# A change to a kernel

A Trainium2 kernel in raw Bass. Each change is traced through the code before it is run; then its result is given, and at the end why.

## The inputs

From the reference program:

~~~python
D_MODEL = 2048
BATCH = 1
SEQ = 1024
DEPTH = 1
D_MIX = D_MODEL
D_CONV = D_MIX // 2
CONV_GROUPS = 8
CONV_WIDTH = 31
D_SSD = D_MIX - D_CONV
SSD_HEAD_DIM = 64
SSD_HEADS = D_SSD // SSD_HEAD_DIM
SSD_GROUPS = 2
SSD_STATE = 128
SSD_CONV_WIDTH = 4
SSD_CHUNK = 128
SSD_XBC = D_SSD + 2 * SSD_GROUPS * SSD_STATE
D_IN_TOTAL = 2 * D_CONV + D_SSD + SSD_XBC + SSD_HEADS
N_EXPERTS = 32
N_EXPERT_GROUPS = 8
EXPERTS_PER_GROUP = N_EXPERTS // N_EXPERT_GROUPS
TOP_K = 2
D_EXPERT = 512
MOE_BLOCK = 128
EPS = 1e-6
kernel_name = "hymba_conformer_ssd_grouped_moe_adaln"
_drawn_inputs = setup_inputs
def setup_inputs(seed: int = 0) -> dict:
    key = jax.random.key(seed)
    ks = jax.random.split(key, 26)
    f32 = jnp.float32
    n = lambda k, s, sc: jax.random.normal(k, s, f32) * sc
    gn = SSD_GROUPS * SSD_STATE
    dt0 = jnp.exp(jax.random.uniform(ks[13], (DEPTH, SSD_HEADS), f32)
                  * (np.log(0.1) - np.log(1e-3)) + np.log(1e-3))
    return {
        "x": n(ks[0], (BATCH, SEQ, D_MODEL), 1.0),
        "c": n(ks[1], (BATCH, D_MODEL), 1.0),
        "w_mod": n(ks[2], (DEPTH, D_MODEL, 6 * D_MODEL), 0.5 * D_MODEL ** -0.5),
        "b_mod": n(ks[3], (DEPTH, 6 * D_MODEL), 0.02),
        "norm1_w": 1.0 + n(ks[4], (DEPTH, D_MODEL), 0.02),
        "w_in": n(ks[5], (DEPTH, D_MODEL, D_IN_TOTAL), D_MODEL ** -0.5),
        "conv_dw_w": n(ks[6], (DEPTH, CONV_WIDTH, D_CONV), CONV_WIDTH ** -0.5),
        "conv_dw_b": n(ks[7], (DEPTH, D_CONV), 0.02),
        "conv_ln_w": 1.0 + n(ks[8], (DEPTH, D_CONV), 0.02),
        "conv_ln_b": n(ks[9], (DEPTH, D_CONV), 0.02),
        "ssd_conv_w": n(ks[10], (DEPTH, SSD_CONV_WIDTH, SSD_XBC), SSD_CONV_WIDTH ** -0.5),
        "ssd_conv_b": n(ks[11], (DEPTH, SSD_XBC), 0.02),
        "a_log": jnp.log(jax.random.uniform(ks[12], (DEPTH, SSD_HEADS), f32, 1.0, 16.0)),
        "dt_bias": dt0 + jnp.log(-jnp.expm1(-dt0)),
        "d_skip": 1.0 + n(ks[14], (DEPTH, SSD_HEADS), 0.02),
        "ssd_norm_w": 1.0 + n(ks[15], (DEPTH, D_SSD), 0.02),
        "w_out": n(ks[16], (DEPTH, D_MIX, D_MODEL), D_MIX ** -0.5),
        "norm2_w": 1.0 + n(ks[17], (DEPTH, D_MODEL), 0.02),
        "w_router": n(ks[18], (D_MODEL, N_EXPERTS), D_MODEL ** -0.5),
        "router_bias": n(ks[19], (N_EXPERTS,), 0.01),
        "w_gate": n(ks[20], (DEPTH, N_EXPERTS, D_MODEL, D_EXPERT), D_MODEL ** -0.5),
        "w_up": n(ks[21], (DEPTH, N_EXPERTS, D_MODEL, D_EXPERT), D_MODEL ** -0.5),
        "w_down": n(ks[22], (DEPTH, N_EXPERTS, D_EXPERT, D_MODEL), D_EXPERT ** -0.5),
        "final_norm_w": 1.0 + n(ks[23], (D_MODEL,), 0.02),
    }
def setup_inputs(seed=0):
    import zlib
    import numpy as np
    out = dict(_drawn_inputs(seed))
    spreads = {}
    factors = {'norm1_w': 3.723,
     'conv_dw_b': 13.842,
     'conv_ln_w': 21.635,
     'conv_ln_b': 23.286,
     'ssd_conv_b': 10.229,
     'd_skip': 51.264,
     'ssd_norm_w': 18.681,
     'final_norm_w': 8.13,
     'norm2_w': 4.422}
    for name, (base, spread) in spreads.items():
        noise = np.random.default_rng([zlib.crc32(name.encode()), seed]).standard_normal(out[name].shape)
        drawn = base * np.exp(spread * noise) if base else spread * noise
        out[name] = __import__('jax').numpy.asarray(drawn.astype(out[name].dtype))
    for name, factor in factors.items():
        out[name] = (out[name] * factor).astype(out[name].dtype)
    return out
~~~

## The kernel

This version passes the check below. Parts that the changes do not touch are left out, as marked.

~~~python
from contextlib import ExitStack
import numpy as np
import concourse.bass as bass
from concourse import mybir
F32 = mybir.dt.float32
U32 = mybir.dt.uint32
I32 = mybir.dt.int32
F32R = mybir.dt.float32r
ALU = mybir.AluOpType
ACT = mybir.ActivationFunctionType
X = mybir.AxisListType.X
ds = bass.ds
P = 128
D = 2048
KT = D // P
SEQ = 1024
TT = SEQ // P
DC = 1024
DS = 1024
CT = DC // P
TAPS = 31
STAPS = 4
XBC = DS + 4 * P
XT = XBC // P
H = 16
HD = 64
COL_G, COL_Z, COL_XBC, COL_DT = DC, 2 * DC, 2 * DC + DS, 2 * DC + DS + XBC
E = 32
G = 8
FE = 512
# ... lines 31 to 37 left out
V_TAP, V_CB, V_LNW, V_LNB, V_STAP, V_SB, V_SNW, V_D, NV = 0, 31, 32, 33, 34, 38, 39, 40, 41
class Order:
    def __init__(self, eng, sem, base=0):
        self.eng, self.sem, self.base, self.n = eng, sem, base, 0
    def __call__(self, ins):
        self.n += 1
        ins.then_inc(self.sem, 1)
        self.eng.wait_ge(self.sem, self.base + self.n)
def hybrid_layer(nc, x, c, w_mod, b_mod, norm1_w, w_in, conv_dw_w, conv_dw_b, conv_ln_w, conv_ln_b,
# ... lines 47 to 49 left out
    w_mod, w_in, w_out = w_mod[0], w_in[0], w_out[0]
# ... lines 51 to 65 left out
    def sem(name):
        assert name not in sems
        sems[name] = nc.alloc_semaphore(name=name)
        return sems[name]
# ... lines 70 to 73 left out
    def sb(stack, name, shape, dt=F32):
        return stack.enter_context(nc.sbuf_tensor(name, shape, dt))
    def row_of(v):
        return v.rearrange("(a n) -> a n", a=1) if len(v.shape) == 1 else v
    def bcast(v, n):
        return row_of(v).broadcast_to((P, n))
    with top:
        ps = top.enter_context(nc.psum_tensor("ps", [P, 8 * 512], F32))
        ident = sb(top, "ident", [P, P])
        ones = sb(top, "ones", [P, P])
# ... lines 84 to 86 left out
        epsc = sb(top, "epsc", [P, 1])
        vecs = sb(top, "vecs", [P, XT, NV])
        dtt = sb(top, "dtt", [P, TT, H])
        da = sb(top, "da", [P, TT, H])
        gw = sb(top, "gw", [P, TT, 2])
        ssqp = sb(top, "ssqp", [P, TT, 4])
        cact = sb(top, "cact", [P, KT])
        ph01 = ExitStack()
        h_at = nc.sbuf_base
        hT = sb(ph01, "hT", [P, KT, SEQ])
# ... lines 97 to 128 stand in the diff
                    pool.memset(ident[:], 0.0).then_inc(s_const, 1)
                    pool.memset(ones[:], 1.0).then_inc(s_const, 1)
                    pool.memset(mean[:], 1.0 / P).then_inc(s_const, 1)
                    pool.memset(tri[:], 1.0).then_inc(s_const, 1)
                    pool.memset(tris[:], 1.0).then_inc(s_const, 1)
                    pool.memset(epsc[:], EPS).then_inc(s_const, 1)
                    pool.memset(vecs[:], 0.0).then_inc(s_const, 1)
                    pool.wait_ge(s_const, 7)
                    pool.affine_select(out=ident[:], in_=ident[:], compare_op=ALU.not_equal, fill=1.0,
                                       base=0, pattern=[[-1, P]], channel_multiplier=1).then_inc(s_const, 1)
                    pool.affine_select(out=tri[:], in_=tri[:], compare_op=ALU.is_ge, fill=0.0,
# ... lines 140 to 304 stand in the diff
                    pool.wait_ge(s_wu[0], 2 * (NA + NB))
                    pool.tensor_copy(wdh, wdt).then_inc(s_wdr, 1)
# ... lines 307 to 312 stand in the diff
                    s = k % 3
                    act.wait_ge(s_w[s], 32 * it + 16 * (k // 3) + 16)
                    act.wait_ge(s_wu[s], 2 * it + k // 3)
                    act.activation(wih[:, s, :, :], wraw_i[:, s, :, :], ACT.Copy).then_inc(s_wr, 1)
                def split_w(dve, k, it):
                    s = k % 3
# ... lines 319 to 332 stand in the diff
                                                     x_[:, t, 512 * h:512 * h + 512],
                                                     start=(t == 0 and n == 0), stop=(t == KT - 1 and n == 2))
                        last.then_inc(s_wu[s], 1)
                def stat(pe, src, done):
                    for h in range(2):
                        last = pe.matmul(ps[:, 3072 + 512 * h:3584 + 512 * h], mean[:], src[:, 512 * h:512 * h + 512],
                                         start=True, stop=True)
                    last.then_inc(done, 1)
                def pe_mean(pe, n):
                    pe.wait_ge(s_conv, n)
                    pe.wait_ge(s_sd, n - 1)
                    stat(pe, acc, s_mean)
                def pe_var(pe, n):
                    pe.wait_ge(s_sq, n)
# ... lines 347 to 354 stand in the diff
                        pe.wait_ge(s_u, it)
                        proj(pe, 1, it)
                        pe_mean(pe, it)
                        pe.wait_ge(s_z, it)
                        proj(pe, 2, it, halves=(0,))
                        pe_var(pe, it)
# ... lines 361 to 364 left out
                    with pe.Fori(1, NB) as it:
                        for r in range(3):
                            pe.wait_ge(s_pad, 3 * it - 2 + r)
# ... lines 368 to 389 left out
                def act_finish(act, n, tile):
                    act.wait_ge(s_nrm, n)
                    act.activation(sq[:], dd[:], ACT.Silu, scale=vecs[:, tile, V_LNW:V_LNW + 1].rearrange("p a b -> p (a b)"),
                                   bias=vecs[:, tile, V_LNB:V_LNB + 1].rearrange("p a b -> p (a b)")).then_inc(s_y, 1)
# ... lines 394 to 409 left out
                def load_mod(act, row):
                    if row < 2 * KT:
                        b, t, m = row // KT, row % KT, row % 4
                        if row >= 4:
                            act.wait_ge(s_wm2u[m], row // 4)
                        act.dma_start(mslot[m], wm2_v[:, t, b * 1024 + 2 * D:(b + 1) * 1024 + 2 * D]).then_inc(s_wm2[m], 16)
                def store_mod(act, b):
                    act.wait_ge(s_wm2u[3], (b + 1) * (KT // 4))
                    act.dma_start(modp_d[b, :, :], macc2[:]).then_inc(s_ms, 16)
                def act_xbc(act, r, it):
                    n = 3 * it + r
                    act.wait_ge(s_cb, n + 1)
                    act.wait_ge(s_xs, 16 * n)
                    act.activation(sg[:], acc[:], ACT.Silu).then_inc(s_xo, 1)
                    act.wait_ge(s_xo, n + 1)
# ... lines 425 to 435 stand in the diff
                        if not first:
                            act_square(act, n)
                        round_w(act, 1, it + 1)
                        if not first:
                            act_sd(act, n)
                        round_w(act, 2, it + 1)
                        act_z(act, it)
                        if not first:
                            act_finish(act, n, ds(it - 1, 1))
                        round_w(act, 3, it + 1)
                        if last:
                            act_pad(act, 0, 0)
                        else:
# ... lines 449 to 458 stand in the diff
                    conv_step(NA - 1, last=True)
                    act.wait_ge(s_zs, 16 * NA)
                    round_w(act, 0, NA + 1)
                    act_square(act, NA)
                    round_w(act, 1, NA + 1)
                    act_sd(act, NA)
                    act_finish(act, NA, ds(NA - 1, 1))
                    act.dma_start(wdt, wi_v[:, :, COL_DT:COL_DT + H], allow_slow_non_contiguous=True).then_inc(s_dtl, 16)
                    act.wait_ge(s_ys, 16 * NA)
# ... lines 468 to 528 left out
                def dve_taps(dve, order, it, k0, k1):
                    for k in range(k0, k1):
# ... lines 531 to 535 left out
                        ins = dve.scalar_tensor_tensor(out=acc[:], in0=u[:, k:k + SEQ], scalar=vcur[:, V_TAP + k:V_TAP + k + 1],
# ... lines 537 to 558 left out
                def dve_mod(dve, row):
# ... lines 560 to 563 left out
                    if t == 0:
                        ins = dve.tensor_scalar(macc2[:], mslot[s], cact[:, t:t + 1], None, ALU.mult)
                    else:
                        ins = dve.scalar_tensor_tensor(out=macc2[:], in0=mslot[s], scalar=cact[:, t:t + 1],
# ... lines 568 to 570 left out
                def dve_xbc(dve, order, r, it):
                    n = 3 * it + r
                    dve.wait_ge(s_pad, n + 1)
                    dve.wait_ge(s_xo, n)
                    order(dve.tensor_scalar(acc[:], xpad[:, 0:SEQ], vcur3[:, r, V_STAP:V_STAP + 1],
                                            vcur3[:, r, V_SB:V_SB + 1], ALU.mult, ALU.add))
                    for k in range(1, STAPS):
                        ins = dve.scalar_tensor_tensor(out=acc[:], in0=xpad[:, k:k + SEQ],
                                                       scalar=vcur3[:, r, V_STAP + k:V_STAP + k + 1],
                                                       in1=acc[:], op0=ALU.mult, op1=ALU.add)
                        if k < STAPS - 1:
                            order(ins)
                    ins.then_inc(s_cb, 1)
                    dve.wait_ge(s_cb, n + 1)
# ... lines 585 to 609 stand in the diff
                        order = Order(dve, o_p1, it * per_it - (per_it - first))
                        dve_conv(dve, order, it)
                        assert order.n == per_it
                    order = Order(dve, o_p1, first + (NA - 1) * per_it)
                    split_w(dve, 0, NA + 1)
                    dve_centre(dve, NA)
# ... lines 616 to 672 left out
        with ExitStack() as st:
# ... lines 674 to 697 left out
            s_xdd, s_dx, s_sp, s_hst = (sem("xdd_ready"), sem("dx_ready"),
# ... lines 699 to 703 left out
            def col(a, j):
# ... lines 705 to 707 left out
            def half(a, g):
                return a[:, 8 * g:8 * g + 8, :]
            with nc.Block() as block:
                @block.sync
                def _(sp):
                    def load(j, b):
                        cols = ds(j * P, P) if not isinstance(j, int) else slice(j * P, (j + 1) * P)
                        sp.dma_start(xc[:, b, :, :], xbc_d[:, :, cols].rearrange("a p n -> p a n")).then_inc(s_ch[b], 16)
                        sp.dma_start(zc[:, b, :, :], zs_d[:, :, cols].rearrange("a p n -> p a n")).then_inc(s_ch[b], 16)
# ... lines 717 to 746 left out
                def pe_outputs(pe, j):
                    pe.wait_ge(s_hst, j)
                    for g in range(2):
                        pe.wait_ge(s_ops[g], j + 1)
                        pe.wait_ge(s_ce[g], j + 1)
                        for h in range(8 * g, 8 * g + 8):
                            q = h // 2
                            dst = ps[:, h * P:(h + 1) * P]
# ... lines 755 to 938 left out
            tmp = sb(st, "tmp", [P, 512])
# ... lines 940 to 959 left out
                def _(sp):
                    for q in range(2):
                        sp.dma_start(slot3[:, q, :], modp_d[q, :, :]).then_inc(s_mp, 16)
                    sp.dma_start(g1row[:], bcast(b_mod[:, 2 * D:3 * D], D)).then_inc(s_mp, 16)
                    with sp.Fori(0, 4) as n:
                        for i, k in enumerate(KORD):
                            sp.lower_val((n * 512 + k * (P * D)) * 4)
                            sp.wait_ge(s_wos[i % 2], 8 * n + max(0, i // 2 - 1))
                            sp.dma_start(wraw_o[:, i % 4, :], wo_v[:, k, ds(n * 512, 512)]).then_inc(s_wo[i % 4], 16)
# ... lines 969 to 1104 left out
            rows = sb(st, "rows", [P, 2, D])
# ... lines 1106 to 1157 left out
                def _(pool):
                    with pool.Fori(0, TT // 2) as i:
                        for b in range(2):
                            pool.lower_val((2 * i + b) * (P * D * 4))
                            pool.wait_ge(s_h2, 2 * i + b + 1)
                            pool.dma_start(h2_d[ds((2 * i + b) * P, P), :], h2c[:, b, :]).then_inc(s_h2s[b], 16)
                    for b in range(2):
                        pool.wait_ge(s_h2s[b], 16 * (TT // 2))
# ... lines 1166 to 1218 left out
        NP, NRAW, NSPL = 12, 6, 4
# ... lines 1220 to 1269 left out
                def _(sp):
                    sp.dma_start(biasr[:], row_of(router_bias).broadcast_to((P, E))).then_inc(s_bi, 16)
                    load_piece(sp, 0, GATE, 0, 0)
                    for m in range(NRAW - 1):
                        load_piece(sp, 0, *STREAM[m], m + 1)
                    sp.wait_ge(s_tab, 1)
                    sp.dma_start(items_d[:, :], itab[:]).then_inc(s_its, 16)
                    sp.dma_start(nitems_d[:, :], nit[0:1, :]).then_inc(s_its, 16)
                    sp.wait_ge(s_its, 32)
                @block.gpsimd
                def _(pool):
                    pool.iota(i128[:], [[1, P]], base=0, channel_multiplier=0).then_inc(s_io, 1)
                    pool.iota(ip[:], [[0, 1]], base=0, channel_multiplier=1).then_inc(s_io, 1)
                    pool.iota(iid[:], [[P, TT], [SEQ, 2]], base=1, channel_multiplier=1).then_inc(s_io, 1)
# ... lines 1284 to 1408 left out
        with ExitStack() as st:
# ... lines 1410 to 1431 left out
            BANK_G, BANK_U, BANK_D, BANK_H, BANK_X = 0, 512, 1024, 3072, 3584
# ... lines 1433 to 1572 left out
                def round_w(act, i, m, last=False):
                    act.wait_ge(s_we[raw(m)], 16 * raw_turn(i, m) + 16)
                    if not (isinstance(i, int) and spl_turn(i, m) == 0):
                        act.wait_ge(s_wu[spl(m)], spl_turn(i, m, last))
                    act.activation(whi[:, spl(m), :], wraw[:, raw(m), :], ACT.Copy).then_inc(s_whi, 1)
# ... lines 1578 to 1619 left out
                def split_w(dve, i, m, last=False):
                    dve.wait_ge(s_whi, i * NP + m + 2 - int(last and m > NEXT_GATE))
                    dve.tensor_tensor(wlo[:, spl(m), :], wraw[:, raw(m), :], whi[:, spl(m), :].bitcast(F32),
                                      ALU.subtract).then_inc(s_wsp[raw(m)], 1)
# ... lines 1624 to 1754 left out
~~~

## The check

Each version is built for the chip and then run in the instruction-level simulator with its race detector on. The run must end, and the outputs must be finite and agree with the reference within bounds. A version can fail by a data race, a semaphore race, a deadlock, NaN or inf, wrong values, a read of memory that it has not written, or a refusal by the build. The simulator fills memory that was never written with NaN and refuses most reads of bytes that still belong to an earlier tile.

## Change 1, to the kernel above

~~~diff
--- before.py
+++ after.py
@@ -97,32 +97,138 @@
         hl = nc.alloc_sbuf_tensor_at("hl", [P, KT, SEQ], F32R, offset=h_at)
         sh1 = sb(ph01, "sh1", [P, KT])
         sc1 = sb(ph01, "sc1", [P, KT])
-        s_const = sem("const_ready")
+        NA, NB = CT, XT // 3
+        ROWS, AHEAD = 3, 4
         with ExitStack() as st:
-            xin = sb(st, "xin", [P, 2, D])
-            junk = sb(st, "junk", [P, D])
-            xn = sb(st, "xn", [P, D])
+            hh_at = nc.sbuf_base
+            hh = sb(st, "hh", [P, KT, SEQ], F32R)
+            wraw_i = sb(st, "wraw_i", [P, 3, 8, P])
+            wih = sb(st, "wih", [P, 3, 8, P], F32R)
+            wil = sb(st, "wil", [P, 3, 8, P], F32R)
+            slot_at = nc.sbuf_base
+            wm2 = sb(st, "wm2", [P, 2, 1024])
+            macc2 = sb(st, "macc2", [P, 1024])
+            sg = sb(st, "sg", [P, SEQ])
+            sq_at = nc.sbuf_base
+            sq = sb(st, "sq", [P, SEQ])
+            acc_at = nc.sbuf_base
+            acc = sb(st, "acc", [P, SEQ])
+            dd = sb(st, "dd", [P, SEQ])
+            u_at = nc.sbuf_base
+            u = sb(st, "u", [P, TAPS - 1 + SEQ])
+            xpad = sb(st, "xpad", [P, STAPS - 1 + SEQ])
+            colv = sb(st, "colv", [P, 3, KT])
+            ccol = sb(st, "ccol", [P, KT])
             ssq = sb(st, "ssq", [P, TT])
             std = sb(st, "std", [P, TT])
             rstd = sb(st, "rstd", [P, TT])
-            wm = sb(st, "wm", [P, 4, 2 * D])
-            macc = sb(st, "macc", [P, 2 * D])
-            ccol = sb(st, "ccol", [P, KT])
-            bcol = sb(st, "bcol", [P, 2, KT])
-            n1col = sb(st, "n1col", [P, KT])
-            vrow = sb(st, "vrow", [V_D, XBC])
             dsk = sb(st, "dsk", [P, H])
-            s_col, s_vrow, s_vz = sem("columns_loaded"), sem("vrow_loaded"), sem("vrow_zeroed")
+            xin = nc.alloc_sbuf_tensor_at("xin", [P, TT, D], F32, offset=hh_at)
+            wmA = nc.alloc_sbuf_tensor_at("wmA", [P, 4, 1024], F32, offset=slot_at)
+            wmB = nc.alloc_sbuf_tensor_at("wmB", [P, 4, 1024], F32, offset=hh_at + 8 * SEQ * 4)
+            maccA = nc.alloc_sbuf_tensor_at("maccA", [P, 2, 1024], F32, offset=u_at)
+            maccB = nc.alloc_sbuf_tensor_at("maccB", [P, 2, 1024], F32, offset=hh_at + 14 * SEQ * 4)
+            junk = nc.alloc_sbuf_tensor_at("junk", [P, D], mybir.dt.bfloat16, offset=sq_at)
+            vrow = nc.alloc_sbuf_tensor_at("vrow", [V_D, XBC], F32, offset=acc_at)
+            mrow = nc.alloc_sbuf_tensor_at("mrow", [3 * KT, P], F32, offset=acc_at + XBC * 4)
+            htmp = (acc, dd, sq)
+            vcur = sb(st, "vcur", [P, NV])
+            vcur3 = sb(st, "vcur3", [P, 3, NV])
+            wdh = wih[:, 0, 0:2, :].rearrange("p a (t h) -> p (a t) h", h=H)
+            wdl = wil[:, 0, 0:2, :].rearrange("p a (t h) -> p (a t) h", h=H)
+            wdt = dd[:, 5 * TT * H:5 * TT * H + KT * H].rearrange("p (t h) -> p t h", h=H)
+            dtb = sb(st, "dtb", [P, H])
+            acol = sb(st, "acol", [P, H])
+            s_const = sem("const_ready")
+            s_cl, s_ml3, s_vrow, s_vz = sem("c_loaded"), sem("mod_rows_loaded"), sem("vrow_loaded"), sem("vrow_zeroed")
             s_cact = sem("c_activated")
-            s_x = [sem(f"x_loaded{b}") for b in range(2)]
-            s_wm = [sem(f"wmod_loaded{q}") for q in range(4)]
-            s_wmfree = [sem(f"wmod_summed{q}") for q in range(4)]
-            s_std, s_sqd, s_xn, s_xtr, s_xev = (sem("x_std"), sem("x_squared"), sem("x_normed"),
-                                                sem("x_transposed"), sem("x_evacuated"))
-            s_macc, s_mcol, s_vtr, o_p0 = (sem("macc_zeroed"), sem("mod_columns"),
-                                           sem("vecs_transposed"), sem("p0_order"))
-            wm_v = w_mod.rearrange("(p t) n -> t p n", t=KT)
+            s_x = [sem(f"x_loaded{j}") for j in range(TT)]
+            s_wm = [sem(f"wmod_loaded{q}") for q in range(8)]
+            s_wmfree = [sem(f"wmod_summed{q}") for q in range(8)]
+            s_std, s_sqd, s_xn, s_xtr, s_xev, s_rst = (sem("x_std"), sem("x_squared"), sem("x_normed"),
+                                                       sem("x_transposed"), sem("x_evacuated"), sem("x_rstd"))
+            s_mcol, s_vtr, s_colv, s_mods = sem("mod_columns"), sem("vecs_transposed"), sem("mod_rows_read"), sem("mods_ready")
+            dx = [dd[:, TT * H * n:TT * H * (n + 1)].rearrange("p (j h) -> p j h", h=H) for n in range(5)]
+            s_w = [sem(f"w_in_loaded{s}") for s in range(3)]
+            s_wr, s_wsp = sem("w_in_rounded"), [sem(f"w_in_split{s}") for s in range(3)]
+            s_wu = [sem(f"w_in_used{s}") for s in range(3)]
+            s_mt, s_mh, s_hlp, s_hld, s_wdr, s_wds = (sem("h_modulated"), sem("h_rounded"), sem("h_split_by_gpsimd"),
+                                                      sem("h_split_by_vector"), sem("w_dt_rounded"), sem("w_dt_split"))
+            mslot = [wm2[:, 0, :], wm2[:, 1, :], sq[:], u[:, TAPS - 1:]]
+            s_wm2 = [sem(f"wmod2_loaded{b}") for b in range(4)]
+            s_wm2u = [sem(f"wmod2_summed{b}") for b in range(4)]
+            s_dtl, s_sig, s_u, s_z, s_conv = (sem("dt_inputs_loaded"), sem("g_sigmoid"), sem("u_ready"),
+                                              sem("z_silu"), sem("conv_done"))
+            s_mean, s_d, s_sq, s_var, s_sd, s_nrm = (sem("mean_done"), sem("centred"), sem("squared"),
+                                                     sem("var_done"), sem("sd_done"), sem("normed"))
+            s_y, s_zs, s_ys, s_ms = sem("conv_out"), sem("z_stored"), sem("y_stored"), sem("modp_stored")
+            s_pad, s_dtc, s_dtt = sem("xbc_padded"), sem("dt_copied"), sem("dt_transposed")
+            s_cb, s_xo, s_xs = sem("xbc_conv_done"), sem("xbc_silu"), sem("xbc_stored")
+            s_pz, s_dtp, s_dx, s_de, o_p1, o_p1b, o_p1c = (sem("pads_zeroed"), sem("dt_projected"), sem("dt_exp_in"),
+                                                    sem("dt_exp_out"), sem("p1a_order"), sem("p1b_order"), sem("p1c_order"))
+            wi_v = w_in.rearrange("(t p) n -> p t n", p=P)
+            wm2_v = w_mod.rearrange("(p t) n -> p t n", t=KT)
+            NPC = 2 * KT
+            def wm_slot(i):
+                return (wmA if i < NPC or i % 8 < 4 else wmB)[:, i % 4, :]
+            def wm_turn(i):
+                if i < NPC:
+                    return i % 4, i // 4
+                m = (i - NPC) % 8
+                return m, (i - NPC) // 8 + (NPC // 4 if m < 4 else 0)
+            def wm_acc(i):
+                return (maccA, maccB)[i // NPC][:, i % 2, :]
+            def by_vector(t):
+                return t >= KT // 2 and t % 2 == 0
+            def split_wait(eng, t):
+                if by_vector(t):
+                    eng.wait_ge(s_hld, (t - KT // 2) // 2 + 1)
+                else:
+                    eng.wait_ge(s_hlp, t + 1 if t < KT // 2 else KT // 2 + (t - KT // 2) // 2 + 1)
             with nc.Block() as block:
+                @block.sync
+                def _(sp):
+                    for j in range(TT):
+                        sp.dma_start(xin[:, j, :], x[j * P:(j + 1) * P, :]).then_inc(s_x[j], 16)
+                    def first(k):
+                        q, r = k // 3, k % 3
+                        if q > 0:
+                            sp.wait_ge(s_wsp[r], 1)
+                        sp.dma_start(wraw_i[:, r, :, :], wi_v[:, 8 * q:8 * q + 8, ds((COL_G, 0, COL_Z)[r], P)]
+                                     ).then_inc(s_w[r], 16)
+                    def mod_piece(i):
+                        m, turn = wm_turn(i)
+                        if turn > 0:
+                            sp.wait_ge(s_wmfree[m], turn)
+                        if i == NPC + 4:
+                            sp.wait_ge(s_xtr, 4 * TT)
+                        col = (i % 2) * D + i // NPC * 1024
+                        sp.dma_start(wm_slot(i), wm2_v[:, i % NPC // 2, col:col + 1024]).then_inc(s_wm[m], 16)
+                    for i in range(2 * NPC):
+                        mod_piece(i)
+                        if i in (NPC // 2, NPC // 2 + 4, NPC // 2 + 8):
+                            first((i - NPC // 2) // 4)
+                    for k in range(3, 6):
+                        first(k)
+                    sp.dma_start(dtb[:], bcast(dt_bias, H)).then_inc(s_dtl, 16)
+                    sp.dma_start(acol[:], bcast(a_log, H)).then_inc(s_dtl, 16)
+                    def load(r, q, col, it):
+                        k = 2 * r + q
+                        if not isinstance(col, int):
+                            sp.lower_val(col * 4)
+                        sp.wait_ge(s_wsp[k % 3], 2 * it + k // 3)
+                        sp.dma_start(wraw_i[:, k % 3, :, :], wi_v[:, 8 * q:8 * q + 8, ds(col, P)]).then_inc(s_w[k % 3], 16)
+                    with sp.Fori(1, NA) as it:
+                        for r, base in enumerate((COL_G, 0, COL_Z)):
+                            for q in range(2):
+                                load(r, q, it * P + base, it)
+                    for r in range(3):
+                        for q in range(2):
+                            load(r, q, COL_XBC + r * P, NA)
+                    with sp.Fori(1, NB) as it:
+                        for r in range(3):
+                            for q in range(2):
+                                load(r, q, it * (3 * P) + (COL_XBC + r * P), it + NA)
                 @block.gpsimd
                 def _(pool):
                     pool.memset(vrow[:], 0.0).then_inc(s_vz, 1)
@@ -140,165 +246,11 @@
                                        base=0, pattern=[[1, P]], channel_multiplier=-1).then_inc(s_const, 1)
                     pool.affine_select(out=tris[:], in_=tris[:], compare_op=ALU.is_gt, fill=0.0,
                                        base=0, pattern=[[1, P]], channel_multiplier=-1).then_inc(s_const, 1)
-                @block.sync
-                def _(sp):
-                    with sp.Fori(0, KT // 4) as i:
-                        for q in range(4):
-                            sp.wait_ge(s_wmfree[q], i)
-                            sp.dma_start(wm[:, q, :], wm_v[ds(4 * i + q, 1), :, 0:2 * D].rearrange("a p n -> (a p) n")
-                                         ).then_inc(s_wm[q], 16)
-                @block.scalar
-                def _(act):
-                    act.dma_start(ccol[:], c.rearrange("a (p t) -> (a p) t", t=KT)).then_inc(s_col, 16)
-                    act.dma_start(bcol[:, 0, :], b_mod[0, 0:D].rearrange("(p t) -> p t", t=KT)).then_inc(s_col, 16)
-                    act.dma_start(bcol[:, 1, :], b_mod[0, D:2 * D].rearrange("(p t) -> p t", t=KT)).then_inc(s_col, 16)
-                    act.dma_start(n1col[:], norm1_w[0].rearrange("(p t) -> p t", t=KT)).then_inc(s_col, 16)
-                    act.wait_ge(s_vz, 1)
-                    rows = [(V_TAP, TAPS, DC, conv_dw_w[0]), (V_CB, 1, DC, conv_dw_b), (V_LNW, 1, DC, conv_ln_w),
-                            (V_LNB, 1, DC, conv_ln_b), (V_STAP, STAPS, XBC, ssd_conv_w[0]), (V_SB, 1, XBC, ssd_conv_b),
-                            (V_SNW, 1, DS, ssd_norm_w)]
-                    for r, n, w, src in rows:
-                        act.dma_start(vrow[r:r + n, 0:w], src).then_inc(s_vrow, 16)
-                    act.dma_start(dsk[:], bcast(d_skip, H)).then_inc(s_vrow, 16)
-                    act.wait_ge(s_col, 64)
-                    act.activation(cact[:], ccol[:], ACT.Silu).then_inc(s_cact, 1)
-                    act.wait_ge(s_const, 10)
-                    with act.Fori(0, TT // 2) as i:
-                        for b in range(2):
-                            act.wait_ge(s_xn, 2 * i)
-                            act.dma_start(xin[:, b, :], x[ds((2 * i + b) * P, P), :]).then_inc(s_x[b], 16)
-                        for b in range(2):
-                            j = 2 * i + b
-                            act.wait_ge(s_x[b], 16 * i + 16)
-                            act.activation(junk[:], xin[:, b, :], ACT.Square,
-                                           accum_out=ssq[:, ds(j, 1)]).then_inc(s_sqd, 1)
-                            act.wait_ge(s_sqd, j + 1)
-                            act.activation(std[:, ds(j, 1)], ssq[:, ds(j, 1)], ACT.Sqrt, bias=epsc[:],
-                                           scale=1.0 / D).then_inc(s_std, 1)
-                            for q in range(4):
-                                act.wait_ge(s_xtr, 4 * j + q + 1)
-                                act.activation(hT[:, 4 * q:4 * q + 4, ds(j * P, P)],
-                                               ps[:, 512 * q:512 * q + 512].rearrange("p (a b) -> p a b", b=P),
-                                               ACT.Copy).then_inc(s_xev, 1)
-                @block.vector
-                def _(dve):
-                    dve.memset(macc[:], 0.0).then_inc(s_macc, 1)
-                    dve.wait_ge(s_macc, 1)
-                    dve.wait_ge(s_cact, 1)
-                    with dve.Fori(0, TT // 2) as i:
-                        order = Order(dve, o_p0, i * 2)
-                        for b in range(2):
-                            j = 2 * i + b
-                            for q in (2 * b, 2 * b + 1):
-                                dve.wait_ge(s_wm[q], 16 * i + 16)
-                                dve.scalar_tensor_tensor(out=macc[:], in0=wm[:, q, :], scalar=cact[:, ds(4 * i + q, 1)],
-                                                         in1=macc[:], op0=ALU.mult, op1=ALU.add).then_inc(s_wmfree[q], 1)
-                                dve.wait_ge(s_wmfree[q], i + 1)
-                            dve.wait_ge(s_std, j + 1)
-                            order(dve.reciprocal(rstd[:, ds(j, 1)], std[:, ds(j, 1)]))
-                            dve.wait_ge(s_xtr, 4 * j)
-                            dve.tensor_scalar(xn[:], xin[:, b, :], rstd[:, ds(j, 1)], None, ALU.mult).then_inc(s_xn, 1)
-                    order = Order(dve, o_p0, TT)
-                    dve.wait_ge(s_vtr, 1)
-                    dve.tensor_copy(vecs[:, :, 0:V_D], ps[:, 2560:2560 + XT * V_D].rearrange("p (a b) -> p a b", b=V_D))
-                    for r in range(2):
-                        dve.tensor_copy(vecs[HD * r:HD * r + HD, 0:CT, V_D],
-                                        dsk[HD * r:HD * r + HD, :].rearrange("p (q r) -> p r q", r=2)[:, r, :])
-                    dve.wait_ge(s_mcol, 1)
-                    order(dve.tensor_tensor(sh1[:], ps[:, 2048:2048 + KT], bcol[:, 0, :], ALU.add))
-                    order(dve.tensor_tensor(sc1[:], ps[:, 2048 + KT:2048 + 2 * KT], bcol[:, 1, :], ALU.add))
-                    order(dve.scalar_tensor_tensor(out=sc1[:], in0=sc1[:], scalar=1.0, in1=n1col[:],
-                                                   op0=ALU.add, op1=ALU.mult))
-                @block.tensor
-                def _(pe):
-                    pe.wait_ge(s_const, 10)
-                    pe.wait_ge(s_vrow, 8 * 16)
-                    for ct in range(XT):
-                        last = pe.transpose(ps[:, 2560 + ct * V_D:2560 + (ct + 1) * V_D],
-                                            vrow[:, ct * P:(ct + 1) * P], ident[0:V_D, 0:V_D])
-                    last.then_inc(s_vtr, 1)
-                    with pe.Fori(0, TT) as j:
-                        pe.wait_ge(s_xn, j + 1)
-                        for q in range(4):
-                            pe.wait_ge(s_xev, 4 * j)
-                            for a in range(4):
-                                t = 4 * q + a
-                                last = pe.transpose(ps[:, t * P:(t + 1) * P],
-                                                    xn[:].rearrange("p (m t) -> p t m", t=KT)[:, t, :], ident[:])
-                            last.then_inc(s_xtr, 1)
-                    pe.wait_ge(s_wmfree[3], KT // 4)
-                    mv = macc[:].rearrange("p (v m t) -> p v t m", v=2, t=KT)
-                    for v in range(2):
-                        for t in range(KT):
-                            last = pe.matmul(ps[:, 2048 + v * KT + t:2049 + v * KT + t], mv[:, v, t, :],
-                                             ones[:, 0:1], start=True, stop=True)
-                    last.then_inc(s_mcol, 1)
-        NA, NB = CT, XT // 3
-        ROWS, AHEAD = 3, 4
-        with ExitStack() as st:
-            hh = sb(st, "hh", [P, KT, SEQ], F32R)
-            wraw_i = sb(st, "wraw_i", [P, 3, 8, P])
-            wih = sb(st, "wih", [P, 3, 8, P], F32R)
-            wil = sb(st, "wil", [P, 3, 8, P], F32R)
-            wm2 = sb(st, "wm2", [P, 2, 1024])
-            macc2 = sb(st, "macc2", [P, 1024])
-            sg = sb(st, "sg", [P, SEQ])
-            u = sb(st, "u", [P, TAPS - 1 + SEQ])
-            acc = sb(st, "acc", [P, SEQ])
-            dd = sb(st, "dd", [P, SEQ])
-            sq = sb(st, "sq", [P, SEQ])
-            xpad = sb(st, "xpad", [P, STAPS - 1 + SEQ])
-            vcur = sb(st, "vcur", [P, NV])
-            vcur3 = sb(st, "vcur3", [P, 3, NV])
-            wdh = wih[:, 0, 0:2, :].rearrange("p a (t h) -> p (a t) h", h=H)
-            wdl = wil[:, 0, 0:2, :].rearrange("p a (t h) -> p (a t) h", h=H)
-            wdt = dd[:, 5 * TT * H:5 * TT * H + KT * H].rearrange("p (t h) -> p t h", h=H)
-            dtb = sb(st, "dtb", [P, H])
-            acol = sb(st, "acol", [P, H])
-            dx = [dd[:, TT * H * n:TT * H * (n + 1)].rearrange("p (j h) -> p j h", h=H) for n in range(5)]
-            s_w = [sem(f"w_in_loaded{s}") for s in range(3)]
-            s_wr, s_wsp = sem("w_in_rounded"), [sem(f"w_in_split{s}") for s in range(3)]
-            s_wu = [sem(f"w_in_used{s}") for s in range(3)]
-            s_mt, s_mh, s_ml, s_wdr, s_wds = (sem("h_modulated"), sem("h_rounded"), sem("h_split"),
-                                              sem("w_dt_rounded"), sem("w_dt_split"))
-            mslot = [wm2[:, 0, :], wm2[:, 1, :], sq[:], u[:, TAPS - 1:]]
-            s_wm2 = [sem(f"wmod2_loaded{b}") for b in range(4)]
-            s_wm2u = [sem(f"wmod2_summed{b}") for b in range(4)]
-            s_dtl, s_sig, s_u, s_z, s_conv = (sem("dt_inputs_loaded"), sem("g_sigmoid"), sem("u_ready"),
-                                              sem("z_silu"), sem("conv_done"))
-            s_mean, s_d, s_sq, s_var, s_sd, s_nrm = (sem("mean_done"), sem("centred"), sem("squared"),
-                                                     sem("var_done"), sem("sd_done"), sem("normed"))
-            s_y, s_zs, s_ys, s_ms = sem("conv_out"), sem("z_stored"), sem("y_stored"), sem("modp_stored")
-            s_pad, s_dtc, s_dtt = sem("xbc_padded"), sem("dt_copied"), sem("dt_transposed")
-            s_cb, s_xo, s_xs = sem("xbc_conv_done"), sem("xbc_silu"), sem("xbc_stored")
-            s_pz, s_dtp, s_dx, s_de, o_p1, o_p1b, o_p1c = (sem("pads_zeroed"), sem("dt_projected"), sem("dt_exp_in"),
-                                                    sem("dt_exp_out"), sem("p1a_order"), sem("p1b_order"), sem("p1c_order"))
-            wi_v = w_in.rearrange("(p t) n -> p t n", t=KT)
-            wm2_v = w_mod.rearrange("(p t) n -> p t n", t=KT)
-            with nc.Block() as block:
-                @block.sync
-                def _(sp):
-                    sp.dma_start(dtb[:], bcast(dt_bias, H)).then_inc(s_dtl, 16)
-                    sp.dma_start(acol[:], bcast(a_log, H)).then_inc(s_dtl, 16)
-                    def load(r, q, col, it):
-                        k = 2 * r + q
-                        if not isinstance(col, int):
-                            sp.lower_val(col * 4)
-                        sp.wait_ge(s_wsp[k % 3], 2 * it + k // 3)
-                        sp.dma_start(wraw_i[:, k % 3, :, :], wi_v[:, 8 * q:8 * q + 8, ds(col, P)]).then_inc(s_w[k % 3], 16)
-                    with sp.Fori(0, NA) as it:
-                        for r, base in enumerate((COL_G, 0, COL_Z)):
-                            for q in range(2):
-                                load(r, q, it * P + base, it)
-                    for r in range(3):
-                        for q in range(2):
-                            load(r, q, COL_XBC + r * P, NA)
-                    with sp.Fori(1, NB) as it:
-                        for r in range(3):
-                            for q in range(2):
-                                load(r, q, it * (3 * P) + (COL_XBC + r * P), it + NA)
-                @block.gpsimd
-                def _(pool):
+                    for t in range(KT):
+                        if not by_vector(t):
+                            pool.wait_ge(s_mh, t + 1)
+                            pool.tensor_tensor(hl[:, t, :], htmp[t % 3][:], hh[:, t, :].bitcast(F32),
+                                               ALU.subtract).then_inc(s_hlp, 1)
                     pool.memset(u[:, 0:TAPS - 1], 0.0).then_inc(s_pz, 1)
                     pool.memset(xpad[:, 0:STAPS - 1], 0.0).then_inc(s_pz, 1)
                     pool.wait_ge(s_dtl, 48)
@@ -307,6 +259,9 @@
                     pool.wait_ge(s_wdr, 1)
                     pool.tensor_tensor(wdl, wdt, wdh.bitcast(F32), ALU.subtract).then_inc(s_wds, 1)
                 def tile_done(eng, r, it):
+                    if isinstance(it, int) and it == 0:
+                        eng.wait_ge(s_wu[r], 2)
+                        return
                     k = 2 * r + 1
                     eng.wait_ge(s_wu[k % 3], 2 * it + k // 3 + 1)
                 def round_w(act, k, it):
@@ -319,14 +274,19 @@
                     dve.wait_ge(s_wr, 6 * it + k + 1)
                     dve.tensor_tensor(wil[:, s, :, :], wraw_i[:, s, :, :], wih[:, s, :, :].bitcast(F32),
                                       ALU.subtract).then_inc(s_wsp[s], 1)
-                def proj(pe, r, it, begin=False, halves=(0, 1)):
+                def proj(pe, r, it, halves=(0, 1)):
                     for q in halves:
                         s = (2 * r + q) % 3
-                        pe.wait_ge(s_wsp[s], 2 * it + (2 * r + q) // 3 + 1)
+                        first = isinstance(it, int) and it == 0
+                        if first:
+                            s = r
+                            pe.wait_ge(s_wsp[s], q + 1)
+                        else:
+                            pe.wait_ge(s_wsp[s], 2 * it + (2 * r + q) // 3 + 1)
                         for k in range(8):
                             t = 8 * q + k
-                            if begin:
-                                pe.wait_ge(s_ml, t + 1)
+                            if first:
+                                split_wait(pe, t)
                             for n, (w, x_) in enumerate(((wih, hh), (wih, hl), (wil, hh))):
                                 for h in range(2):
                                     last = pe.matmul(ps[:, 1024 * r + 512 * h:1024 * r + 512 * h + 512], w[:, s, k, :],
@@ -347,8 +307,39 @@
                     stat(pe, sq, s_var)
                 @block.tensor
                 def _(pe):
-                    for r in range(3):
-                        proj(pe, r, 0, begin=(r == 0))
+                    pe.wait_ge(s_const, 10)
+                    for j in range(TT):
+                        pe.wait_ge(s_xn, j + 1)
+                        for q in range(4):
+                            if j >= 2:
+                                pe.wait_ge(s_xev, 4 * (j - 2) + q + 1)
+                            for a in range(4):
+                                t = 4 * q + a
+                                bank = 2048 * (j % 2) + 512 * q
+                                last = pe.transpose(ps[:, bank + a * P:bank + (a + 1) * P],
+                                                    xin[:, j, t * P:(t + 1) * P], ident[:])
+                            last.then_inc(s_xtr, 1)
+                    pe.wait_ge(s_vrow, 8 * 16)
+                    pe.wait_ge(s_ml3, 48)
+                    pe.wait_ge(s_xev, 4 * TT)
+                    for ct in range(XT):
+                        pe.transpose(ps[:, 3072 + ct * V_D:3072 + (ct + 1) * V_D],
+                                     vrow[:, ct * P:(ct + 1) * P], ident[0:V_D, 0:V_D])
+                    pe.transpose(ps[:, 3712:3712 + 3 * KT], mrow[:], ident[0:3 * KT, 0:3 * KT]).then_inc(s_vtr, 1)
+                    def mod_columns(half):
+                        for i in (2 * NPC - 2, 2 * NPC - 1) if half else (NPC - 2, NPC - 1):
+                            m, turn = wm_turn(i)
+                            pe.wait_ge(s_wmfree[m], turn + 1)
+                        for t in range(KT // 2):
+                            for v in range(2):
+                                at = 3584 + v * KT + half * (KT // 2) + t
+                                last = pe.matmul(ps[:, at:at + 1], (maccA, maccB)[half][:, v, t * P:(t + 1) * P],
+                                                 ones[:, 0:1], start=True, stop=True)
+                        last.then_inc(s_mcol, 1)
+                    for q in range(2):
+                        mod_columns(q)
+                        for r in range(3):
+                            proj(pe, r, 0, halves=(q,))
                     def three(it):
                         pe.wait_ge(s_sig, it)
                         proj(pe, 0, it)
@@ -425,11 +416,46 @@
                     act.dma_start(xbc_d[n, :, :], sg[:]).then_inc(s_xs, 16)
                 @block.scalar
                 def _(act):
+                    act.dma_start(ccol[:], c.rearrange("a (p t) -> (a p) t", t=KT)).then_inc(s_cl, 16)
+                    for n, src in enumerate((b_mod[0, 0:D], b_mod[0, D:2 * D], norm1_w[0])):
+                        act.dma_start(mrow[n * KT:(n + 1) * KT, :], src.rearrange("(t p) -> t p", p=P)).then_inc(s_ml3, 16)
+                    act.wait_ge(s_vz, 1)
+                    rows = [(V_TAP, TAPS, DC, conv_dw_w[0]), (V_CB, 1, DC, conv_dw_b), (V_LNW, 1, DC, conv_ln_w),
+                            (V_LNB, 1, DC, conv_ln_b), (V_STAP, STAPS, XBC, ssd_conv_w[0]), (V_SB, 1, XBC, ssd_conv_b),
+                            (V_SNW, 1, DS, ssd_norm_w)]
+                    for r, n, w, src in rows:
+                        act.dma_start(vrow[r:r + n, 0:w], src).then_inc(s_vrow, 16)
+                    act.dma_start(dsk[:], bcast(d_skip, H)).then_inc(s_vrow, 16)
+                    act.wait_ge(s_cl, 16)
+                    act.activation(cact[:], ccol[:], ACT.Silu).then_inc(s_cact, 1)
+                    act.wait_ge(s_const, 10)
+                    for g in range(2):
+                        for j in range(4 * g, 4 * g + 4):
+                            act.wait_ge(s_x[j], 16)
+                            if j > 0:
+                                act.wait_ge(s_sqd, j)
+                            act.activation(junk[:], xin[:, j, :], ACT.Square, accum_out=ssq[:, j:j + 1]).then_inc(s_sqd, 1)
+                        act.wait_ge(s_sqd, 4 * g + 4)
+                        act.activation(std[:, 4 * g:4 * g + 4], ssq[:, 4 * g:4 * g + 4], ACT.Sqrt, bias=epsc[:],
+                                       scale=1.0 / D).then_inc(s_std, 1)
+                    for j in range(TT):
+                        for q in range(4):
+                            act.wait_ge(s_xtr, 4 * j + q + 1)
+                            bank = 2048 * (j % 2) + 512 * q
+                            act.activation(hT[:, 4 * q:4 * q + 4, j * P:(j + 1) * P],
+                                           ps[:, bank:bank + 512].rearrange("p (a b) -> p a b", b=P),
+                                           ACT.Copy).then_inc(s_xev, 1)
                     for k in range(3):
                         round_w(act, k, 0)
-                    for t in range(KT):
+                    def round_h(t):
                         act.wait_ge(s_mt, t + 1)
-                        act.activation(hh[:, t, :], (acc, dd)[t % 2][:], ACT.Copy).then_inc(s_mh, 1)
+                        act.activation(hh[:, t, :], htmp[t % 3][:], ACT.Copy).then_inc(s_mh, 1)
+                    for t in range(KT // 2):
+                        round_h(t)
+                    for k in range(3, 6):
+                        round_w(act, k, 0)
+                    for t in range(KT // 2, KT):
+                        round_h(t)
                     def conv_step(it, first=False, last=False):
                         n = it
                         round_w(act, 0, it + 1)
@@ -449,10 +475,7 @@
                             act_gates(act, it + 1)
                         round_w(act, 4, it + 1)
                         round_w(act, 5, it + 1)
-                    round_w(act, 3, 0)
                     act_gates(act, 0)
-                    round_w(act, 4, 0)
-                    round_w(act, 5, 0)
                     conv_step(0, first=True)
                     with act.Fori(1, NA - 1) as it:
                         conv_step(it)
@@ -585,25 +608,77 @@
                 @block.vector
                 def _(dve):
                     per_it = TAPS + 1
+                    def norm_x(g):
+                        dve.wait_ge(s_std, g + 1)
+                        dve.reciprocal(rstd[:, 4 * g:4 * g + 4], std[:, 4 * g:4 * g + 4]).then_inc(s_rst, 1)
+                        dve.wait_ge(s_rst, g + 1)
+                        for j in range(4 * g, 4 * g + 4):
+                            dve.tensor_scalar(xin[:, j, :], xin[:, j, :], rstd[:, j:j + 1], None, ALU.mult).then_inc(s_xn, 1)
+                    def mod_piece(i):
+                        m, turn = wm_turn(i)
+                        t = i % NPC // 2
+                        dve.wait_ge(s_wm[m], 16 * turn + 16)
+                        if t == 0:
+                            ins = dve.tensor_scalar(wm_acc(i), wm_slot(i), cact[:, 0:1], None, ALU.mult)
+                        else:
+                            before, turns = wm_turn(i - 2)
+                            dve.wait_ge(s_wmfree[before], turns + 1)
+                            ins = dve.scalar_tensor_tensor(out=wm_acc(i), in0=wm_slot(i), scalar=cact[:, t:t + 1],
+                                                           in1=wm_acc(i), op0=ALU.mult, op1=ALU.add)
+                        ins.then_inc(s_wmfree[m], 1)
+                    def mods(half):
+                        cols = slice(half * (KT // 2), (half + 1) * (KT // 2))
+                        dve.wait_ge(s_mcol, half + 1)
+                        for v, dst in enumerate((sh1, sc1)):
+                            ins = dve.tensor_tensor(dst[:, cols], ps[:, 3584 + v * KT + cols.start:3584 + v * KT + cols.stop],
+                                                    colv[:, v, cols], ALU.add)
+                            ins.then_inc(s_mods, 1)
+                        dve.wait_ge(s_mods, 3 * half + 2)
+                        dve.scalar_tensor_tensor(out=sc1[:, cols], in0=sc1[:, cols], scalar=1.0, in1=colv[:, 2, cols],
+                                                 op0=ALU.add, op1=ALU.mult).then_inc(s_mods, 1)
+                        dve.wait_ge(s_mods, 3 * half + 3)
+                    def modulate(t):
+                        if t >= 3:
+                            split_wait(dve, t - 3)
+                        dve.tensor_scalar(htmp[t % 3][:], hT[:, t, :], sc1[:, t:t + 1], sh1[:, t:t + 1],
+                                          ALU.mult, ALU.add).then_inc(s_mt, 1)
+                    def split_h(t):
+                        dve.wait_ge(s_mh, t + 1)
+                        dve.tensor_tensor(hl[:, t, :], htmp[t % 3][:], hh[:, t, :].bitcast(F32), ALU.subtract).then_inc(s_hld, 1)
+                    norm_x(0)
+                    norm_x(1)
+                    dve.wait_ge(s_cact, 1)
+                    for i in range(NPC):
+                        mod_piece(i)
                     for k in range(3):
                         split_w(dve, k, 0)
-                    for t in range(KT):
-                        tmp = (acc, dd)[t % 2]
-                        if t >= 2:
-                            dve.wait_ge(s_ml, t - 1)
-                        dve.tensor_scalar(tmp[:], hT[:, t, :], sc1[:, t:t + 1], sh1[:, t:t + 1],
-                                          ALU.mult, ALU.add).then_inc(s_mt, 1)
-                        if t >= 1:
-                            dve.wait_ge(s_mh, t)
-                            dve.tensor_tensor(hl[:, t - 1, :], (acc, dd)[(t - 1) % 2][:], hh[:, t - 1, :].bitcast(F32),
-                                              ALU.subtract).then_inc(s_ml, 1)
-                    dve.wait_ge(s_mh, KT)
-                    dve.tensor_tensor(hl[:, KT - 1, :], dd[:], hh[:, KT - 1, :].bitcast(F32), ALU.subtract).then_inc(s_ml, 1)
-                    dve.wait_ge(s_ml, KT)
+                    dve.wait_ge(s_vtr, 1)
+                    dve.tensor_copy(vecs[:, :, 0:V_D], ps[:, 3072:3072 + XT * V_D].rearrange("p (a b) -> p a b", b=V_D))
+                    for r in range(2):
+                        dve.tensor_copy(vecs[HD * r:HD * r + HD, 0:CT, V_D],
+                                        dsk[HD * r:HD * r + HD, :].rearrange("p (q r) -> p r q", r=2)[:, r, :])
+                    dve.tensor_copy(colv[:].rearrange("p v t -> p (v t)"), ps[:, 3712:3712 + 3 * KT]).then_inc(s_colv, 1)
+                    dve.wait_ge(s_colv, 1)
+                    dve.wait_ge(s_xtr, 4 * TT)
+                    mod_piece(NPC)
+                    mod_piece(NPC + 1)
+                    mods(0)
+                    for t in range(KT // 2):
+                        modulate(t)
+                        mod_piece(NPC + 2 + t)
+                    for i in range(NPC + 2 + KT // 2, 2 * NPC):
+                        mod_piece(i)
+                    for k in range(3, 6):
+                        split_w(dve, k, 0)
+                    mods(1)
+                    for t in range(KT // 2, KT):
+                        modulate(t)
+                        if by_vector(t - 1):
+                            split_h(t - 1)
+                    for t in range(KT - 3, KT):
+                        split_wait(dve, t)
                     dve.wait_ge(s_pz, 2)
                     order = Order(dve, o_p1)
-                    for k in range(3, 6):
-                        split_w(dve, k, 0)
                     dve_conv(dve, order, 0, first=True)
                     first = order.n
                     with dve.Fori(1, NA) as it:
~~~

### Trace

1. Hunks in order.
 - Allocation: the two stacks become one. `xin`, `wmB`, `maccB` alias `hh`; `wmA` aliases `wm2/macc2/sg`; `maccA` aliases `u/xpad`; `junk` aliases `sq`; `vrow/mrow` alias `acc/dd`. `wi_v` becomes `(t p)`. New semaphores are added.
 - SP: x loads, 64 modulation pieces, six first weight loads, loops from 1.
 - GpSimd: takes 12 of the 16 `hl` subtractions.
 - `tile_done`, `proj`: iteration 0 uses slot `r`.
 - PE: x transposes over all eight banks, vectors at 3072, rows at 3712, mod columns at 3584, two-part `proj`.
 - ACT: squares, evacuations, two groups of rounds.
 - DVE: norms, pieces, `colv`, `mods`, `modulate`, `split_h`.

2. Space in bytes, each tensor rounded up to 32. Top: five [P,P] tensors 2560 (`mean`, `tri`, `tris` are declared in left-out lines), `epsc` 32, `vecs` 1984, `dtt` and `da` 1024, `gw` 64, `ssqp` 128, `cact` 64: 5856. `hT`, `sh1`, `sc1`: 65664. Stack: `hh` 65536, weights 36864, `wm2` 8192, five 4096 tiles 20480, `u` 4224, `xpad` 4128, `colv` 192, `ccol` 64, `ssq/std/rstd` 96, `dsk` 64, `vcur` 192, `vcur3` 512, `dtb/acol` 128: 140672. Total 212192, against about 208 KiB on the Trainium skill's SBUF page. It fits, by several hundred bytes.

3. Alias sizes. `xin` 8·2048·4 = 65536 equals `hh`. `wmA` 16384 equals 8192+4096+4096. `maccA` 8192 fits in 4216+4108. `vrow` 6144 plus `mrow` 512 fits in 8192. `junk` in bf16 is 4096. All hold.

4. Does an alias get overwritten early? `wmB` covers `xin` j=4,5; its first use is i=36, where SP waits `s_xtr` 32. `maccB` covers j=7; DVE waits `s_xtr` 32 before `mod_piece(NPC)`. `hh` tiles 0..7 are written after `s_mt`, which follows that wait. Tiles 8..15 follow `mods(1)`, hence `s_mcol` 2 and every piece. The memsets of `u` and `xpad` follow `s_mh` 16. `junk` ends before `s_std` 2, and `vrow` is read before `s_vtr`. Closed.

5. Piece counts. i=31: slot 3, turn 7, DVE waits 128. i=32: slot 0, turn 8, SP waits `s_wmfree[0]` 8. i=36: slot 4, turn 0, no free wait. i=34 on DVE waits for i=32 as (0,8), value 9. i=63: slot 7, turn 3. Each accumulator chain waits on its predecessor. Consistent.

6. First weights. `first(3)` waits `s_wsp[0]` 1; `round_w(3,0)` waits `s_w[0]` 32 and `s_wu[0]` 1. PE waits `s_wsp[r]` q+1. Iteration 1 begins with `s_wu[s]` 2 and `s_wsp[0]` 3, which matches two uses per slot. `tile_done` at iteration 0 waits `s_wu[r]` 2. Counts agree.

7. Layout. `hT[p,t]` now holds x[128t+p]. `wi_v` uses the same split, `mrow` transposed gives src[128t+p], and `maccA[:, v, t*P:(t+1)*P]` gives the same column. The c and w_mod contraction keeps `(p t)` on both sides. The values match.

8. h chain. At t=3 DVE waits `s_hlp` 1. At t=8 it waits 6. At t=11 it waits `s_hld` 1, met by `split_h(8)` issued at t=9. At t=15 `split_h(14)` runs, and the last waits are `s_hlp` 11, `s_hld` 4, `s_hlp` 12. `hl[:,t]` overwrites `hT[:,t]` only after `s_mh`, which follows the `modulate` read. Closed.

9. Deadlock? ACT's round 3 needs the PE half-0 projections and SP's `first(3)`, which follows all pieces. DVE finishes all pieces before `split_w(3)`, and those pieces need no ACT round 3. PE's half 0 needs GpSimd splits 0..7, fed by ACT `round_h(0..7)`, placed earlier. `mod_columns(1)` follows half 0. There is no cycle.

10. PSUM x phase. j even uses banks 0..3, j odd uses banks 4..7. j≥2 waits `s_xev` 4(j−2)+q+1, so each bank is evacuated first. The vector transposes wait `s_xev` 32. Vectors fill 3072..3551, bank 6. The rows at 3712..3759 are in bank 7.

11. Mod columns start at 3584, also bank 7. What orders the DVE read `dve.tensor_copy(colv..., ps[:, 3712:3712 + 3 * KT])` against the PE writes `ps[:, at:at + 1]` of `mod_columns(0)`? PE waits only for pieces 30 and 31: `s_wmfree[2]` and `s_wmfree[3]` at 8. DVE gives those increments before `split_w(0..2)`, the `vecs` copy and the `colv` copy. `s_colv` is waited on by DVE alone. PE goes from the `s_vtr` transpose straight to `mod_columns(0)`, with no wait on the copy.

12. Can they meet in time? By DMA volume the transposes end well before piece 31, so PE stands ready for its sixteen fp32 matmuls. DVE spends about 1.2 µs on each of three splits, then the 480-column copy, then reads bank 7. The matmul burst may or may not still be running. The columns differ (3584..3615 against 3712..3759), but the Trainium skill's PSUM page says that a TensorE write and a VectorE read of one bank and quadrant collide even at disjoint columns. The kernel before kept its vector copy (bank 5) and mod columns (bank 4) in separate banks. This suspicion stays open as a fault.

13. Other bank 7 pairs. `mods(0)` reads before pieces 62 and 63 let `mod_columns(1)` start. `mods(1)` precedes the conv that releases `stat`. The `proj` matmuls use banks 0..5. Only the `colv` read is unordered.

14. Operands: the `junk` output is bf16 but `accum_out` is fp32 `ssq`, and the GpSimd subtraction touches SBUF only. The total number of semaphores cannot be formed from the printed lines. `load_mod` call sites are left out.

15. Weighing: aliases, counts, layout and waits hold. The one fault is the unordered bank 7 pair, PE `mod_columns(0)` against DVE's `colv` copy. It is unordered on every schedule, though a true overlap depends on timing and no bytes are shared. The forecast is a bank conflict, with real room for a pass.

Verdict before the run: it fails with a data race (chance of passing: 45 in 100).

### Result

The version failed with a data race.

~~~text
PsumBankConflict: PSUM bank conflict (core 0): PE WRITE(ps) and the earlier DVE READ(ps) both use PSUM bank 7, partitions 0-31, and nothing orders them: the earlier instruction is DVE instruction #49 and engine PE is only synchronized with DVE instructions through #42.
Prior Instruction I-2630 : DVE TensorCopy out=[dt.float32@colv_set:[[48, 128], [1, 48]]] in=[dt.float32@ps_set+3712:[[4096, 128], [1, 48]]]  update:S[mod_rows_read]++1
Current Instruction I-539 :  PE Matmult wait:S[wmod_summed3]>=8 out=[dt.float32@ps_set+3584:[[4096, 128], [1, 1]]] in=[dt.float32@ones_set:[[128, 128], [1, 1]], dt.float32@maccA_53_set:[[2048, 128], [1, 128]]] start_tensor_calc=True stop_tensor_calc=True tile_size=(128, 128) tile_position=(0, 0) 
~~~

## Trying a fix

Steps 11 and 12 found this fault: DVE #49 is the `colv` copy from 3712 (`mod_rows_read`), and the PE matmul at 3584 waits only for `wmod_summed3` 8, which covers DVE through #42. PE needs `s_colv` 1 before `mod_columns(0)`; this keeps the PSUM layout.

~~~diff
--- before.py
+++ after.py
@@ -337,4 +337,5 @@
                                                  ones[:, 0:1], start=True, stop=True)
                         last.then_inc(s_mcol, 1)
+                    pe.wait_ge(s_colv, 1)
                     for q in range(2):
                         mod_columns(q)
~~~

`s_colv` reaches 1 only when the bank 7 copy completes, so every `mod_columns` write follows it. DVE reaches the copy after ACT's first three rounds and `s_vtr`, neither of which needs `mod_columns(0)`, so no cycle forms. The bank 7 reads of `mods(0)` and `mods(1)` are ordered by pieces 62 and 63, and by `s_conv`. The counts and space stay unchanged. The main risk is a later fault that the first one hid, in the new aliases or in left-out lines. Chance of passing: 83 in 100.

The patched version passed the check.

The pass confirms that `pe.wait_ge(s_colv, 1)` orders bank 7 without a deadlock; the patched version was not run on a chip. The patch cures the fault and gives up only the overlap of `mod_columns(0)` with DVE's work up to the `colv` copy. The matmul in the message carries the one wait on `wmod_summed3`; just before it `mod_columns(0)` also waits for `s_wmfree[2]` at 8, which DVE gives before the copy too.

## Why change 1 failed

The rule, from the message and the Trainium skill's PSUM page, is that two engines may not be in one bank and quadrant without order, even at disjoint columns. Before the change the two biases came by DMA into `bcol`, and the vector copy and the mod columns had banks 5 and 4 to themselves.

On a chip (not run) an overlap in time would raise the collision error and could corrupt `colv`; the missing order makes it possible, not certain.

The trace in hindsight. The forecast was right. Step 11 decided it: it named the exact pair and saw that `s_colv` "is waited on by DVE alone". Step 12 supplied the rule for disjoint columns.

Step 12 also guessed from DMA volume that "PE stands ready"; the message gives the DVE read as the earlier instruction, so it does not support that guess. The same step passes over the two `dsk` copies between the `vecs` copy and the `colv` copy.

Step 15's "real room for a pass" is not borne out: the checker objects that "nothing orders them". The space sum (212192), piece turns and split waits recount correctly. Step 14 left the semaphore total and `load_mod` calls open; the pass of the patched version shows that neither fails this check.

To carry over. When PSUM regions are repacked into shared banks, list for each bank and quadrant every access by each engine, and find the wait that orders each pair of accesses on different engines, even where the columns are disjoint. Here the missing one held a PE write behind a DVE read.
